# Two-block decoder trunk with retention, memory attention and dilated attention

A Trainium2 kernel in Tile, and a series of changes to it. Each change is traced through the code, then its result is given.

The kernel splits fp32 weights and activations into high and low F32R parts and sums three products per block in PSUM. DMA fills `wraw`, the Scalar and Vector engines write the `wspl` halves, and the Tensor engine accumulates into two-bank tiles `acc0` to `acc2`. Attention steps take one bank each through `bank()`, from tag `att` or the first half of an `acc2` tile. Python generators in `pending` and `woven` interleave attention, splitting and the `strassen` products with the dense loops. Tile derives all ordering from tile accesses and from the slots of each tag.

## The inputs

The reference program's inputs, by name, type and shape:

~~~text
x: float32 [1, 256, 2048]
mem: float32 [1, 256, 2048]
norm_a: float32 [1, 2048]
w_in_a: float32 [1, 2048, 8192]
w_out_a: float32 [1, 3072, 2048]
norm_b: float32 [1, 2048]
w_in_b: float32 [1, 2048, 10240]
w_out_b: float32 [1, 3072, 2048]
w_mem_kv: float32 [2, 2048, 2048]
mem_norm_g: float32 [2048]
kv_norm_g: float32 [2048]
w_kv: float32 [2048, 12288]
final_norm_g: float32 [2048]
~~~

## The kernel

This version passes the check below.

~~~python
from collections import deque
from contextlib import ExitStack
import concourse.bass as bass
import concourse.tile as tile
from concourse import mybir
from concourse._compat import with_exitstack
from concourse.masks import make_identity
F32 = mybir.dt.float32
F32R = mybir.dt.float32r
AF = mybir.ActivationFunctionType
ALU = mybir.AluOpType
AX = mybir.AxisListType
P = 128
D = 2048
S = 256
KT = D // P
EPS = 1e-6
ISQ = float(128.0) ** -0.5
AHEAD = 100
RAW = 6
BIG = 30
SPL = 5
@with_exitstack
def yoco_trunk_kernel(
    ctx: ExitStack,
    tc: tile.TileContext,
    x, xt, memt,
    w_ac, w_ar, w_oa, w_b, w_ob, w_mk, w_mv, w_kc, w_vs,
    g_a, g_b, g_mem, g_kv, g_f,
    rope, decay, mask, out,
):
    nc = tc.nc
    pe, act, dve, pool, sp = nc.tensor, nc.scalar, nc.vector, nc.gpsimd, nc.sync
    const = ctx.enter_context(tc.tile_pool(name="const", bufs=1))
    big = ctx.enter_context(tc.tile_pool(name="big", bufs=BIG))
    wraw = ctx.enter_context(tc.tile_pool(name="wraw", bufs=RAW))
    wspl = ctx.enter_context(tc.tile_pool(name="wspl", bufs=SPL))
    tmp = ctx.enter_context(tc.tile_pool(name="tmp", bufs=2))
    small = ctx.enter_context(tc.tile_pool(name="small", bufs=4))
    psum = ctx.enter_context(tc.tile_pool(name="psum", bufs=1, space=bass.MemoryType.PSUM))
    dram = ctx.enter_context(tc.tile_pool(name="dram", bufs=1, space=bass.MemoryType.DRAM))
    turns = {"acc": 0, "att": 0, "spill": 0}
    woven = deque()
    def big_tile(dt=F32):
        return big.tile([P, 4, 256], dt, name="big")
    def big_pair():
        return big_tile(F32R), big_tile(F32R)
    def cols_pair():
        return [big.tile([P, 2, 2, S], F32R, name="big") for _ in range(2)]
    def xh(part, a):
        return part[a // 2][:, a % 2, 0, :]
    def xl(part, a):
        return part[a // 2][:, a % 2, 1, :]
    def xhl(part, a):
        return part[a // 2][:, a % 2].rearrange("p h s -> p (h s)")
    def flat(t):
        return t.rearrange("p a b -> p (a b)")
    def rows(t):
        return flat(t).rearrange("p (t c) -> p t c", t=2)
    def half(t, i):
        return flat(t)[:, i * 512:(i + 1) * 512]
    def two(ps):
        return ps.rearrange("p (a b) -> p a b", a=2)
    def twice(b):
        return b.unsqueeze(1).to_broadcast([P, 2, S])
    def acc_tile(name=None):
        if name is None:
            name = ("acc0", "acc1")[0 if woven else turns["acc"] % 2]
            turns["acc"] += 1
        return psum.tile([P, 2, 2, S], F32, name=name)
    def bank():
        turns["att"] += 1
        if not woven and turns["att"] % 3 == 0:
            return acc_tile("acc2")[:, 0].rearrange("p h s -> p (h s)")
        return psum.tile([P, 512], F32, name="att", bufs=2)
    def split(hi, lo, src):
        act.copy(hi, src)
        dve.tensor_tensor(lo, src, hi.bitcast(F32), ALU.subtract)
    def mm3(o, ah, al, bh, bl, first, last):
        pe.matmul(o, lhsT=ah, rhs=bh, start=first, stop=False, skip_group_check=True)
        pe.matmul(o, lhsT=ah, rhs=bl, start=False, stop=False, skip_group_check=True)
        pe.matmul(o, lhsT=al, rhs=bh, start=False, stop=last, skip_group_check=True)
    pending = deque()
    def step():
        while pending:
            try:
                next(pending[0])
                return
            except StopIteration:
                pending.popleft()
    def drain():
        while pending:
            step()
    def weave(n=1):
        for _ in range(n):
            while woven:
                try:
                    next(woven[0])
                    break
                except StopIteration:
                    woven.popleft()
    gain = const.tile([P, 4, KT], F32, name="gain")
    GA, GB, GM, GK = range(4)
    act.dma_start(out=gain[:, GM, :], in_=g_mem)
    warm = small.tile([P, 2], F32, name="warm", bufs=1)
    dve.memset(warm, 0.0)
    act.activation(warm, warm, AF.Tanh)
    ones = const.tile([P, P], F32, name="ones")
    dve.memset(ones, 1.0)
    warm_ps = bank()
    for _ in range(10):
        pe.matmul(warm_ps[:, 0:P], lhsT=ones, rhs=ones, start=True, stop=True)
    ident = const.tile([P, P], F32, name="ident")
    make_identity(nc, ident)
    mhalf = const.tile([P, 2], F32, name="mhalf")
    dve.memset(mhalf, -0.5)
    for i, g in ((GA, g_a), (GB, g_b), (GK, g_kv)):
        pool.dma_start(out=gain[:, i, :], in_=g)
    rope_t = const.tile([P, 2, S], F32, name="rope_t")
    pool.dma_start(out=rope_t, in_=rope)
    mask_t = const.tile([P, 2, 512], F32, name="mask_t")
    pool.dma_start(out=mask_t, in_=mask)
    class Norm:
        def __init__(self, name):
            self.name = name
            self.n = 0
        def add(self, src):
            for i in range(src.shape[-1] // 512):
                sq = tmp.tile([P, 512], F32, name="sm")
                act.activation(sq, src[:, i * 512:(i + 1) * 512], AF.Square)
                for a in range(2):
                    sv = sq[:, a * S:(a + 1) * S]
                    if self.n == 0:
                        self.sq = const.tile([P, S], F32, name="sqsum")
                        dve.tensor_copy(self.sq, sv)
                    else:
                        dve.tensor_tensor(self.sq, self.sq, sv, ALU.add)
                    self.n += 1
                yield
        def finish(self):
            for _ in range(4):
                yield
            ps = bank()
            for t in range(2):
                pe.matmul(ps[:, t:t + 1], lhsT=self.sq[:, t * P:(t + 1) * P], rhs=ones[:, 0:1],
                          start=(t == 0), stop=(t == 1), skip_group_check=True)
            self.rstd(ps[:, 0:2])
            for _ in range(3):
                yield
            self.spread()
        def rstd(self, ss):
            self.r = const.tile([P, 2], F32, name=f"r_{self.name}")
            dve.tensor_scalar(self.r, ss, 1.0 / D, EPS, ALU.mult, ALU.add)
            pool.tensor_tensor(self.r, self.r, mhalf, ALU.pow)
        def spread(self):
            ps = bank()
            for t in range(2):
                dg = tmp.tile([P, 512], F32, name="p")[:, 0:P]
                dve.tensor_scalar(dg, ident, self.r[:, t:t + 1], None, ALU.mult)
                pe.matmul(ps[:, t * P:(t + 1) * P], lhsT=ones, rhs=dg, start=(t == 0), stop=(t == 1), skip_group_check=True)
            self.b = const.tile([P, S], F32, name="nb", bufs=2)
            act.copy(self.b, ps[:, 0:S])
        def factors(self):
            nm = self.name
            self.bh = const.tile([P, S], F32, name="nbh")
            dve.tensor_scalar(self.bh, self.b, 0.5, None, ALU.mult)
            for f, v in (("hr", 0.5), ("sc", 1.0 / 16.0), ("nsc", -1.0 / 16.0), ("nsd", -ISQ)):
                o = const.tile([P, 2], F32, name=f"{f}_{nm}")
                dve.tensor_scalar(o, self.r, v, None, ALU.mult)
                setattr(self, f, o)
    class SplitCols:
        def __init__(self, src, g):
            self.src, self.g, self.raw, self.parts = src, g, {}, {}
        def load(self, i):
            if i not in self.raw:
                self.raw[i] = big_tile()
                sp.dma_start(out=self.raw[i], in_=self.src[:, i])
            return self.raw[i]
        def halves(self, i):
            if i not in self.parts:
                rv = self.load(i)
                self.parts[i] = part = cols_pair()
                for a in range(4):
                    gs = gain[:, self.g, 4 * i + a:4 * i + a + 1]
                    act.activation(xh(part, a), rv[:, a, :], AF.Copy, scale=gs)
                    dve.scalar_tensor_tensor(xl(part, a), rv[:, a, :], gs, xh(part, a).bitcast(F32), ALU.mult, ALU.subtract)
                    yield
        def __getitem__(self, i):
            for _ in self.halves(i):
                pass
            return self.parts[i]
    class SplitMix:
        def __init__(self):
            self.m, self.parts = {}, {}
        def tile(self, j):
            self.m[j] = big_tile()
            return self.m[j]
        def halves(self, j):
            if j not in self.parts:
                self.parts[j] = part = cols_pair()
                for i in range(2):
                    split(part[i][:, :, 0, :], part[i][:, :, 1, :], self.m[j][:, 2 * i:2 * i + 2, :])
                    yield
        def __getitem__(self, j):
            for _ in self.halves(j):
                pass
            return self.parts[j]
    def split_weights(raw, g, k0, n, wh, wl):
        with tc.high_priority(AHEAD):
            if g is None:
                split(wh, wl, raw)
                return
            w = 1024 // n
            for i in range(n):
                cs = slice(i * w, (i + 1) * w)
                gs = gain[:, g, k0 + i:k0 + i + 1]
                act.activation(wh[:, cs], raw[:, cs], AF.Copy, scale=gs)
                dve.scalar_tensor_tensor(wl[:, cs], raw[:, cs], gs, wh[:, cs].bitcast(F32), ALU.mult, ALU.subtract)
    def weights(src, g, k0, n, keep=False):
        raw = wraw.tile([P, 1024], F32, name="raw")
        sp.dma_start(out=raw, in_=src)
        if keep:
            wh, wl = flat(big_tile(F32R)), flat(big_tile(F32R))
        else:
            wh = wspl.tile([P, 1024], F32R, name="wh")
            wl = wspl.tile([P, 1024], F32R, name="wl")
        split_weights(raw, g, k0, n, wh, wl)
        w = 1024 // n
        return [(wh[:, i * w:(i + 1) * w], wl[:, i * w:(i + 1) * w]) for i in range(n)]
    def dense_cols_first(xs, xsrc, w, evict):
        ps = [acc_tile(), acc_tile()]
        for j in range(4):
            xs.raw[j] = big_tile()
            raw = [wraw.tile([P, 1024], F32, name="raw") for _ in range(2)]
            for a in range(4):
                cs = slice(a * S, (a + 1) * S)
                us = slice((a % 2) * 512, (a % 2) * 512 + 512)
                sp.dma_start(out=xs.raw[j][:, a, :], in_=xsrc[:, j, a, :])
                sp.dma_start(out=raw[a // 2][:, us].rearrange("p (i c) -> p i c", i=2), in_=w[0, :, j, :, cs].rearrange("i p c -> p i c"))
            halves = xs.halves(j)
            for u in range(2):
                wt = wspl.tile([P, 1024], F32R, name="wh")
                lt = wspl.tile([P, 1024], F32R, name="wl")
                for b in range(2):
                    a = 2 * u + b
                    us = slice(b * 512, (b + 1) * 512)
                    next(halves, None)
                    split(wt[:, us], lt[:, us], raw[u][:, us])
                    wh, wl = wt[:, us], lt[:, us]
                    part = xs.parts[j]
                    first, last = j == 0 and a == 0, j == 3 and a == 3
                    for ct in range(4):
                        c2 = slice(ct * P, (ct + 1) * P)
                        o = ps[ct // 2][:, ct % 2]
                        pe.matmul(o.rearrange("p h s -> p (h s)"), lhsT=wh[:, c2], rhs=xhl(part, a),
                                  start=first, stop=False, skip_group_check=True)
                        pe.matmul(o[:, 0, :], lhsT=wl[:, c2], rhs=xh(part, a), start=False, stop=last, skip_group_check=True)
            for _ in halves:
                pass
        for i in range(2):
            evict(i, ps[i])
    def dense_cols(xs, w, c, evict, g=None, name=None):
        for i in range(2):
            if woven and i:
                ps = [psum.tile([P, 512], F32, name="att", bufs=2).rearrange("p (c h s) -> p c h s", c=1, h=2) for _ in range(2)]
                at = [p[:, 0] for p in ps]
            else:
                ps = acc_tile(name if i == 0 else None)
                at = [ps[:, ct] for ct in range(2)]
            for j in range(4):
                part = xs[j]
                for a, (wh, wl) in enumerate(weights(w[c, i, j], g, 4 * j, 4)):
                    first, last = j == 0 and a == 0, j == 3 and a == 3
                    for ct in range(2):
                        cs = slice(ct * P, (ct + 1) * P)
                        pe.matmul(at[ct].rearrange("p h s -> p (h s)"), lhsT=wh[:, cs], rhs=xhl(part, a),
                                  start=first, stop=False, skip_group_check=True)
                        pe.matmul(at[ct][:, 0, :], lhsT=wl[:, cs], rhs=xh(part, a),
                                  start=False, stop=last, skip_group_check=True)
                    if a % 2:
                        step()
                weave((2, 2, 1, 0)[j])
            if woven:
                with tc.high_priority(AHEAD // 2):
                    evict(i, ps)
                weave(3)
            else:
                evict(i, ps)
    def combine(raw, out):
        for jj in range(2):
            x11, x21 = raw[jj][:, :, 0:P], raw[jj][:, :, P:S]
            x12, x22 = raw[jj + 2][:, :, 0:P], raw[jj + 2][:, :, P:S]
            last = {}
            for name, u, v in ((5, x21, x22), (7, x21, x11), (6, x11, 5), (3, x12, 6)):
                d = tmp.tile([P, 4, P], F32, name=("sm", "p")[name % 2 if name != 5 else 0])
                dve.tensor_tensor(d, u, last.get(v) if isinstance(v, int) else v, ALU.subtract)
                last[name] = d
                t = big.tile([P, 2, 4, P], F32R, name="big")
                split(t[:, 0], t[:, 1], d)
                out[name, jj] = t
                yield
    def strassen(parts, comb, w, done, banks=[]):
        if not banks:
            t1, t2 = acc_tile("acc1"), acc_tile("acc2")
            banks.extend(t[:, i].rearrange("p h s -> p (h s)") for t in (t1, t2) for i in range(2))
        def own(kh, t):
            return lambda kt: (xh(parts[2 * kh + kt // 4], kt % 4)[:, t * P:(t + 1) * P], xl(parts[2 * kh + kt // 4], kt % 4)[:, t * P:(t + 1) * P])
        def com(n):
            return lambda kt: (comb[n, kt // 4][:, 0, kt % 4, :], comb[n, kt // 4][:, 1, kt % 4, :])
        def load(q, d):
            t = wraw.tile([P, 1024], F32, name="raw")
            sp.dma_start(out=t, in_=w[q, d])
            return t
        def ahead(f, *args):
            with tc.high_priority(AHEAD):
                f(*args)
        def product(ps, src, x, d, start, stop):
            wh = wspl.tile([P, 1024], F32R, name="wh")
            wl = wspl.tile([P, 1024], F32R, name="wl")
            ahead(split, wh, wl, src)
            for i in range(2):
                h, l = x(2 * d + i)
                cs = slice(i * 512, (i + 1) * 512)
                first, last = start and i == 0, stop and i == 1
                pe.matmul(ps, lhsT=h, rhs=wh[:, cs], start=first, stop=False, skip_group_check=True)
                pe.matmul(ps, lhsT=h, rhs=wl[:, cs], start=False, stop=False, skip_group_check=True)
                pe.matmul(ps, lhsT=l, rhs=wh[:, cs], start=False, stop=last, skip_group_check=True)
        b0, b1, b2, b3 = banks
        banks[:3] = [b2, b0, b1]
        keep = []
        o1, o2 = rows(big_tile()), rows(big_tile())
        for d in range(4):
            w11, w12, w22 = (load(q, d) for q in range(3))
            s1, s2 = flat(big_tile()), flat(big_tile())
            ahead(dve.tensor_tensor, s1, w11, w12, ALU.add)
            ahead(dve.tensor_tensor, w12, w12, w22, ALU.add)
            ahead(dve.tensor_tensor, s2, s1, w22, ALU.add)
            keep.append(s2)
            f, l = d == 0, d == 3
            product(b0, w12, com(7), d, f, l)
            if l:
                with tc.high_priority(2 * AHEAD):
                    c7 = tmp.tile([P, 512], F32, name="p12")
                    act.copy(c7, b0)
            yield
            product(b1, s1, com(5), d, f, l)
            if l:
                with tc.high_priority(2 * AHEAD):
                    c5 = tmp.tile([P, 512], F32, name="p")
                    act.copy(c5, b1)
            yield
            product(b2, w22, com(3), d, f, l)
            yield
            product(b3, w11, own(0, 0), d, f, l)
            if l:
                with tc.high_priority(2 * AHEAD):
                    dve.tensor_tensor(c5, c5, b3, ALU.subtract)
                    dve.tensor_tensor(o1[:, 1, :], b3, c7, ALU.subtract)
                    dve.tensor_tensor(o2[:, 0, :], b2, c5, ALU.add)
                    dve.tensor_tensor(o2[:, 1, :], c7, c5, ALU.add)
            yield
        for d in range(4):
            w21, s2 = load(3, d), keep[d]
            f, l = d == 0, d == 3
            product(b0, s2, com(6), d, f, l)
            if l:
                with tc.high_priority(2 * AHEAD):
                    for o, op in ((o2[:, 0, :], ALU.add), (o2[:, 1, :], ALU.add), (o1[:, 1, :], ALU.subtract)):
                        dve.tensor_tensor(o, o, b0, op)
            yield
            ahead(dve.tensor_tensor, s2, s2, w21, ALU.add)
            product(b1, s2, own(1, 1), d, f, l)
            if l:
                with tc.high_priority(2 * AHEAD):
                    dve.tensor_tensor(o1[:, 1, :], o1[:, 1, :], b1, ALU.add)
            yield
            product(b3, w21, own(1, 0), d, False, l)
            if l:
                with tc.high_priority(2 * AHEAD):
                    act.copy(o1[:, 0, :], b3)
                    done(o1, o2)
            yield
    def dense(xs, w, c, g=None, order=(0, 1, 2, 3), both=None, after=None):
        pt = acc_tile().rearrange("p t h s -> p t (h s)")
        ps = [pt[:, t, :] for t in range(2)]
        n = 4 * len(order)
        k = 0
        late = []
        def row_part(t, part, a, wh, wl, first, last):
            ts = slice(t * P, (t + 1) * P)
            pe.matmul(ps[t], lhsT=xh(part, a)[:, ts], rhs=wh, start=first, stop=False)
            pe.matmul(ps[t], lhsT=xh(part, a)[:, ts], rhs=wl, start=False, stop=False)
            pe.matmul(ps[t], lhsT=xl(part, a)[:, ts], rhs=wh, start=False, stop=last)
        for j in order:
            if len(order) > 4 and j == order[-1]:
                drain()
            part = xs[j]
            for u in range(2):
                keep = both is not None and k >= both
                for a, (wh, wl) in enumerate(weights(w[c, j, u], g, 4 * j + 2 * u, 2, keep), 2 * u):
                    first, last = k == 0, k == n - 1
                    k += 1
                    row_part(0, part, a, wh, wl, first, last)
                    if keep:
                        late.append((1, part, a, wh, wl, first, last))
                    else:
                        row_part(1, part, a, wh, wl, first, last)
                    step()
                    if len(order) > 4 and k % 2 == 0:
                        step()
        if after is not None:
            after(ps[0])
        for args in late:
            row_part(*args)
        return ps
    def fold(out, ps, f=1.0):
        o = two(out)
        parts = [(o[:, c:c + 1], p) for c, p in enumerate(ps)] if isinstance(ps, list) else [(o, ps)]
        for v, p in parts:
            if f == 1.0:
                act.copy(v, p[:, :, 1, :])
                dve.tensor_tensor(v, p[:, :, 0, :], v, ALU.add)
            else:
                act.activation(v, p[:, :, 1, :], AF.Copy, scale=f)
                dve.scalar_tensor_tensor(v, p[:, :, 0, :], f, v, ALU.mult, ALU.add)
    def cols_plain(*job):
        o = big_tile()
        dense_cols(*job[:3], lambda i, ps: fold(half(o, i), ps), *job[3:])
        return o
    def cols_plain2(*job):
        h, l = big_pair()
        def evict(i, ps):
            s_ = tmp.tile([P, 512], F32, name="sm")
            fold(s_, ps)
            split(half(h, i), half(l, i), s_)
        dense_cols(*job[:3], evict, *job[3:])
        return h, l
    def cols_scaled(b, *job, name=None):
        o = big_tile()
        def evict(i, ps):
            fold(half(o, i), ps)
            if b is not None:
                scale_half(o, i, b)
        dense_cols(*job[:3], evict, *job[3:], name=name)
        return o
    def scale_half(o, i, b):
        dve.tensor_tensor(two(half(o, i)), two(half(o, i)), twice(b), ALU.mult)
    def split_big(o):
        h, l = big_pair()
        split(flat(h), flat(l), flat(o))
        return h, l
    def rows_scaled(ps, r):
        o = rows(big_tile())
        for t in range(2):
            act.activation(o[:, t, :], ps[t], AF.Copy, scale=r[:, t:t + 1])
        return o
    def rows_scaled2(ps, r):
        h, l = big_pair()
        h, l = rows(h), rows(l)
        for t in range(2):
            act.activation(h[:, t, :], ps[t], AF.Copy, scale=r[:, t:t + 1])
            dve.scalar_tensor_tensor(l[:, t, :], ps[t], r[:, t:t + 1], h[:, t, :].bitcast(F32), ALU.mult, ALU.subtract)
        return h, l
    def gate_rows(ps, hr):
        o = rows(big_tile())
        for t in range(2):
            act.activation(o[:, t, :], ps[t], AF.Tanh, scale=hr[:, t:t + 1])
            dve.scalar_tensor_tensor(o[:, t, :], o[:, t, :], 1.0, ps[t], ALU.add, ALU.mult)
        return o
    def gate_cols(bh, *job):
        o = big_tile()
        def evict(i, ps):
            hv = half(o, i)
            fold(hv, ps, 0.5 if bh is None else 1.0)
            if bh is not None:
                dve.tensor_tensor(two(hv), two(hv), twice(bh), ALU.mult)
            th = tmp.tile([P, 512], F32, name="sm")
            act.activation(th, hv, AF.Tanh)
            dve.scalar_tensor_tensor(hv, th, 1.0, hv, ALU.add, ALU.mult)
        dense_cols(*job[:3], evict, *job[3:])
        return o
    def rotary(cosr, sinr, *job):
        h, l = big_pair()
        def evict(i, ps):
            z = tmp.tile([P, 512], F32, name="p12")
            fold(z, ps)
            s_ = two(z)
            a = tmp.tile([P, 2, S], F32, name="p")
            b = tmp.tile([P, 2, S], F32, name="sm")
            dve.tensor_tensor(a, s_, twice(cosr), ALU.mult)
            dve.tensor_tensor(b[0:64], s_[64:128], twice(sinr)[64:128], ALU.mult)
            dve.tensor_tensor(b[64:128], s_[0:64], twice(sinr)[0:64], ALU.mult)
            dve.tensor_tensor(flat(a), flat(a), flat(b), ALU.add)
            split(half(h, i), half(l, i), flat(a))
        dense_cols(*job[:3], evict, *job[3:])
        return h, l
    def mem_attention(q, k, v, gt, nrm, m):
        ph, pl = big_pair()
        ps_p = {}
        def scores(t):
            ts = slice(t * P, (t + 1) * P)
            ps = bank()
            for hd in range(2):
                for dt in range(2):
                    i = 2 * hd + dt
                    mm3(ps[:, hd * S:(hd + 1) * S], q[0][:, i, ts], q[1][:, i, ts], k[0][:, i, :], k[1][:, i, :], i == 0, i == 3)
            mx = small.tile([P, 2], F32, name="mx")
            dve.reduce_max(mx, two(ps), AX.X)
            nm = small.tile([P, 2], F32, name="nm")
            dve.tensor_scalar(nm, mx, nrm.nsc[:, t:t + 1], None, ALU.mult)
            p = tmp.tile([P, 512], F32, name="p")
            ls = small.tile([P, 2], F32, name="ls")
            for hd in range(2):
                act.activation(p[:, hd * S:(hd + 1) * S], ps[:, hd * S:(hd + 1) * S], AF.Exp,
                               bias=nm[:, hd:hd + 1], scale=nrm.sc[:, t:t + 1], accum_out=ls[:, hd:hd + 1])
            rl = small.tile([P, 2], F32, name="rl")
            dve.reciprocal(rl, ls)
            for hd in range(2):
                hs = slice(hd * S, (hd + 1) * S)
                dve.tensor_scalar(p[:, hs], p[:, hs], rl[:, hd:hd + 1], None, ALU.mult)
            ps_p[t] = p
        def turn(t):
            pt = bank()
            for i in range(4):
                pe.transpose(pt[:, i * P:(i + 1) * P], ps_p[t][:, i * P:(i + 1) * P], ident)
            pv = pt.rearrange("p (a b) -> p a b", a=4)
            ts = slice(t * P, (t + 1) * P)
            split(ph[:, :, ts], pl[:, :, ts], pv)
        def mixed(hd):
            po = bank()
            for dt in range(2):
                cs = slice(hd * S + dt * P, hd * S + (dt + 1) * P)
                for mt in range(2):
                    mm3(po[:, dt * S:(dt + 1) * S], v[0][:, mt, cs], v[1][:, mt, cs], ph[:, 2 * hd + mt, :], pl[:, 2 * hd + mt, :],
                        dt == 0 and mt == 0, dt == 1 and mt == 1)
            dve.tensor_tensor(half(m, hd), po, half(gt, hd), ALU.mult)
        scores(0)
        yield
        scores(1)
        yield
        yield
        turn(0)
        yield
        turn(1)
        yield
        yield
        mixed(0)
        yield
        mixed(1)
        yield
    def retention(h0, u, q, k, v, gt, hr, m):
        sd, mx = {}, {}
        def scores(i):
            dc = tmp.tile([P, 512], F32, name="sm")
            sp.dma_start(out=dc, in_=decay[h0 + i])
            ps = bank()
            for kt in range(2):
                ks = slice(kt * P, (kt + 1) * P)
                mm3(ps[:, kt * S:(kt + 1) * S], k[0][:, u + i, ks], k[1][:, u + i, ks], q[0][:, u + i, :], q[1][:, u + i, :], kt == 0, kt == 1)
            s = tmp.tile([P, 512], F32, name="p")
            dve.tensor_tensor(s, ps, dc, ALU.mult)
            sh = tmp.tile([P, 2, S], F32R, name="ph")
            sl = tmp.tile([P, 2, S], F32R, name="pl")
            split(flat(sh), flat(sl), s)
            sd[i] = (sh, sl)
        def values(i):
            sh, sl = sd[i]
            es = slice(i * S, (i + 1) * S)
            po = bank()
            for t in range(2):
                ts = slice(t * P, (t + 1) * P)
                for kt in range(2):
                    mm3(po[:, t * S:(t + 1) * S], sh[:, kt, ts], sl[:, kt, ts], v[0][:, kt, es], v[1][:, kt, es],
                        t == 0 and kt == 0, t == 1 and kt == 1)
            sq = small.tile([P, 2], F32, name="sq")
            junk = tmp.tile([P, 512], F32, name="sm")
            for t in range(2):
                act.activation(junk[:, t * S:(t + 1) * S], po[:, t * S:(t + 1) * S], AF.Square, accum_out=sq[:, t:t + 1])
            cf = small.tile([P, 2], F32, name="cf")
            dve.tensor_scalar(cf, sq, 1.0 / 256.0, EPS, ALU.mult, ALU.add)
            pool.tensor_tensor(cf, cf, mhalf[:, 0:2], ALU.pow)
            dve.tensor_tensor(cf, cf, hr, ALU.mult)
            mx[i] = tmp.tile([P, 512], F32, name="p12")
            for t in range(2):
                dve.scalar_tensor_tensor(mx[i][:, t * S:(t + 1) * S], po[:, t * S:(t + 1) * S], cf[:, t:t + 1], gt[:, t, es],
                                         ALU.mult, ALU.mult)
        def turn(i):
            ps = bank()
            for dt in range(2):
                for t in range(2):
                    pe.transpose(ps[:, dt * S + t * P:dt * S + (t + 1) * P], mx[i][:, t * S + dt * P:t * S + (dt + 1) * P], ident)
            act.copy(half(m, i), ps)
        scores(0)
        yield
        scores(1)
        yield
        yield
        values(0)
        yield
        values(1)
        yield
        yield
        turn(0)
        yield
        turn(1)
        yield
    def dilated(q, k, v, gt, nsd, m):
        ps_p, pt_ = {}, {}
        def scores(hd, t):
            ts = slice(t * P, (t + 1) * P)
            ps = bank()
            mm3(ps[:, 0:S], q[0][0][:, hd, ts], q[0][1][:, hd, ts], k[0][0][:, hd, :], k[0][1][:, hd, :], True, False)
            for i in (1, 2):
                pe.matmul(ps[:, P + i * P:2 * P + i * P], lhsT=q[i][:, hd, ts], rhs=k[i][:, hd, ts],
                          start=False, stop=(i == 2), skip_group_check=True)
            sm = tmp.tile([P, 512], F32, name="sm")
            mn = small.tile([P, 1], F32, name="mn")
            dve.tensor_tensor_reduce(out=sm, in0=ps, in1=mask_t[:, t, :], scale=nsd[:, t:t + 1], scalar=3.0e38,
                                     op0=ALU.add, op1=ALU.min, accum_out=mn)
            p = tmp.tile([P, 512], F32, name="p")
            ls = small.tile([P, 1], F32, name="ls1")
            act.activation(p, sm, AF.Exp, bias=mn, scale=-1.0, accum_out=ls)
            rl = small.tile([P, 1], F32, name="rl1")
            dve.reciprocal(rl, ls)
            dve.tensor_scalar(p, p, rl, None, ALU.mult)
            ps_p[hd, t] = p
        def turn(hd, t):
            ts = slice(t * P, (t + 1) * P)
            if t == 0:
                pt_[hd] = (tmp.tile([P, 2, S], F32R, name="ph"), tmp.tile([P, 2, S], F32R, name="pl"),
                           tmp.tile([P, 2, S], F32, name="p12"))
            ph, pl, p12 = pt_[hd]
            pt = bank()
            for i in range(4):
                pe.transpose(pt[:, i * P:(i + 1) * P], ps_p[hd, t][:, i * P:(i + 1) * P], ident)
            pv = pt.rearrange("p (a b) -> p a b", a=4)
            split(ph[:, :, ts], pl[:, :, ts], pv[:, 0:2, :])
            act.copy(p12[:, :, ts], pv[:, 2:4, :])
        def mixed(hd):
            hs = slice(hd * P, (hd + 1) * P)
            ph, pl, p12 = pt_[hd]
            po = bank()[:, 0:S]
            for kt in range(2):
                mm3(po, v[0][0][:, kt, hs], v[0][1][:, kt, hs], ph[:, kt, :], pl[:, kt, :], kt == 0, False)
            for i in (1, 2):
                for t in range(2):
                    ts = slice(t * P, (t + 1) * P)
                    pe.matmul(po[:, ts], lhsT=v[i][:, t, hs], rhs=p12[:, i - 1, ts], start=False, stop=(i == 2 and t == 1),
                              skip_group_check=True)
            dve.tensor_tensor(m[:, hd, :], po, gt[:, hd, :], ALU.mult)
        units = [(hd, t) for hd in range(4) for t in range(2)]
        for n in range(len(units) + 4):
            if n < len(units):
                scores(*units[n])
                yield
            if 0 <= n - 1 < len(units):
                hd, t = units[n - 1]
                turn(hd, t)
                yield
            if n >= 3 and n % 2 == 1 and (n - 3) // 2 < 4:
                mixed((n - 3) // 2)
                yield
    def turn_cols(xr, yt):
        for i in range(2):
            ps = bank()
            for ct in range(2):
                for t in range(2):
                    cs = slice((2 * i + ct) * P, (2 * i + ct + 1) * P)
                    pe.transpose(ps[:, ct * S + t * P:ct * S + (t + 1) * P], xr[:, t, cs], ident)
            act.copy(half(yt, i), ps)
            yield
    class Scaled:
        def __init__(self, g):
            self.g, self.src, self.raw, self.parts, self.gens = g, {}, {}, {}, {}
        def start(self, j):
            self.gens[j] = self.make(j)
            return self.gens[j]
        def make(self, j):
            self.raw[j] = big_tile()
            self.parts[j] = part = cols_pair()
            for i in range(2):
                for a in (2 * i, 2 * i + 1):
                    gs = gain[:, self.g, 4 * j + a:4 * j + a + 1]
                    dve.tensor_scalar(self.raw[j][:, a, :], self.src[j][:, a, :], gs, None, ALU.mult)
                split(part[i][:, :, 0, :], part[i][:, :, 1, :], self.raw[j][:, 2 * i:2 * i + 2, :])
                yield
        def __getitem__(self, j):
            for _ in self.gens[j]:
                pass
            return self.parts[j]
    def spill(t):
        d = dram.tile([P, 1024], F32, name=f"spill{turns['spill']}")
        turns["spill"] += 1
        pool.dma_start(out=d, in_=t)
        return d
    def fetch(d):
        t = big_tile()
        pool.dma_start(out=flat(t), in_=d)
        return t
    n_m, n_x = Norm("m"), Norm("x")
    ms = SplitCols(memt, GM)
    xs = SplitCols(xt, GA)
    def stats_m():
        for i in range(4):
            yield from n_m.add(flat(ms.raw[i]))
        yield from n_m.finish()
        yield
        for i in range(2):
            scale_half(mk0, i, n_m.b)
            yield
        mk_a.append(split_big(mk0))
        yield
    def stats_x():
        for i in range(4):
            yield from n_x.add(flat(xs.raw[i]))
        yield from n_x.finish()
        yield
        n_x.factors()
        dve.tensor_tensor(cosr, cosr, n_x.b, ALU.mult)
        dve.tensor_tensor(sinr, sinr, n_x.b, ALU.mult)
        yield
        for i in range(4):
            yield from xs.halves(i)
    mk_a = []
    cosr, sinr = rope_t[:, 0, :], rope_t[:, 1, :]
    mk0 = big_tile()
    dense_cols_first(ms, memt, w_mk[0, 0:1], lambda i, ps: fold(half(mk0, i), ps))
    pending.append(stats_m())
    mk1 = cols_scaled(None, ms, w_mk[0], 1, name="acc2")
    drain()
    for i in range(2):
        scale_half(mk1, i, n_m.b)
    mk_a.append(split_big(mk1))
    def load_x():
        for i in range(4):
            xs.load(i)
            for _ in range(4):
                yield
    pending.append(load_x())
    pending.append(stats_x())
    mv_a = [rows_scaled2(dense(ms, w_mv[0], c), n_m.r) for c in range(2)]
    drain()
    mix = SplitMix()
    for c in range(2):
        mq = cols_plain2(xs, w_ac, 4 + c)
        gm = gate_cols(n_x.bh, xs, w_ac, 6 + c)
        pending.append(mem_attention(mq, mk_a[c], mv_a[c], gm, n_x, mix.tile(4 + c)))
        pending.append(mix.halves(4 + c))
    for hg in range(2):
        qT = rotary(cosr, sinr, xs, w_ac, hg)
        kT = rotary(cosr, sinr, xs, w_ac, 2 + hg)
        for u in range(2):
            m = 2 * hg + u
            v = rows_scaled2(dense(xs, w_ar, m), n_x.r)
            gt = gate_rows(dense(xs, w_ar, 4 + m), n_x.hr)
            pending.append(retention(2 * m, 2 * u, qT, kT, v, gt, n_x.hr, mix.tile(m)))
            pending.append(mix.halves(m))
    x1, x1d = [], []
    yk, yb = Scaled(GK), Scaled(GB)
    ms2 = SplitCols(memt, GM)
    part = const.tile([P, 2, 4], F32, name="part")
    ORDER = (4, 5, 0, 1, 2, 3)
    for c in range(4):
        xr = rows(big_tile())
        sp.dma_start(out=xr, in_=x[:, :, c * 512:(c + 1) * 512])
        if c > 1:
            pending.append(ms2.halves(2 * c - 4))
            pending.append(ms2.halves(2 * c - 3))
        ps = dense(mix, w_oa, c, order=ORDER)
        for t in range(2):
            dve.tensor_tensor(xr[:, t, :], xr[:, t, :], ps[t], ALU.add)
            junk = tmp.tile([P, 512], F32, name="sm")
            act.activation(junk, xr[:, t, :], AF.Square, accum_out=part[:, t, c:c + 1])
        x1d.append(spill(xr.rearrange("p t c -> p (t c)")))
        x1.append(xr)
    n_y = Norm("y")
    for f, v in (("sc", 1.0 / 16.0), ("nsc", -1.0 / 16.0), ("nsd", -ISQ)):
        o = const.tile([P, 2], F32, name=f"{f}_y")
        dve.memset(o, v)
        setattr(n_y, f, o)
    comb = {}
    def make_y():
        ss = small.tile([P, 2], F32, name="ss")
        dve.tensor_reduce(ss, part, AX.X, ALU.add)
        n_y.rstd(ss)
        yield
        for c in range(4):
            for t in range(2):
                act.activation(x1[c][:, t, :], x1[c][:, t, :], AF.Copy, scale=n_y.r[:, t:t + 1])
            yield
            yk.src[c] = yb.src[c] = big_tile()
            yield from turn_cols(x1[c], yk.src[c])
            yield from yk.start(c)
    pending.append(make_y())
    mk_b = [spill(flat(cols_scaled(n_m.b, ms2, w_mk[1], c))) for c in range(2)]
    mv_b = [spill(rows_scaled(dense(ms2, w_mv[1], c), n_m.r).rearrange("p t c -> p (t c)")) for c in range(2)]
    drain()
    kd, vd = {}, {}
    def done(p):
        def f(o1, o2):
            for n, o in ((2 * p, o1), (2 * p + 1, o2)):
                vd[n // 4, n % 4] = spill(o.rearrange("p t c -> p (t c)"))
        return f
    pending.append(combine(yk.raw, comb))
    for i in range(3):
        for hg in range(4):
            kd[i, hg] = spill(flat(cols_plain(yk, w_kc, 4 * i + hg)))
            if not kd.keys() - {(0, 0)}:
                drain()
                for p in range(6):
                    woven.append(strassen(yk, comb, w_vs[p], done(p)))
    while woven:
        weave()
    mkb2, mvb2 = {}, {}
    def split_big_rows(o):
        h, l = big_pair()
        split(flat(h), flat(l), flat(o))
        return rows(h), rows(l)
    def split_kv(c):
        mkb2[c] = split_big(fetch(mk_b[c]))
        yield
        mvb2[c] = split_big_rows(fetch(mv_b[c]))
        yield
    for j in range(4):
        pending.append(yb.start(j))
    mix = SplitMix()
    for c in range(2):
        pending.append(split_kv(c))
        mq = cols_plain2(yb, w_b, 16 + c)
        drain()
        gm = gate_cols(None, yb, w_b, 18 + c)
        pending.append(mem_attention(mq, mkb2[c], mvb2[c], gm, n_y, mix.tile(4 + c)))
    for hg in range(4):
        q, k, v = [], [], []
        for i in range(3):
            q.append((cols_plain2 if i == 0 else cols_plain)(yb, w_b, 4 * i + hg))
            kk = fetch(kd[i, hg])
            k.append(split_big(kk) if i == 0 else kk)
            vv = fetch(vd[i, hg])
            v.append(split_big_rows(vv) if i == 0 else rows(vv))
        if hg == 3:
            pending.append(mix.halves(4))
            pending.append(mix.halves(5))
        gt = gate_cols(None, yb, w_b, 12 + hg)
        pending.append(dilated(q, k, v, gt, n_y.nsd, mix.tile(hg)))
    x1 = [rows(fetch(d)) for d in x1d]
    part2 = const.tile([P, 2, 4], F32, name="part")
    def finish_chunk(c, t, ps):
        y = x1[c][:, t, :]
        dve.tensor_tensor(y, y, ps, ALU.add)
        junk = tmp.tile([P, 512], F32, name="sm")
        act.activation(junk, y, AF.Square, accum_out=part2[:, t, c:c + 1])
    def gain_chunk(c, t, gf):
        y = x1[c][:, t, :]
        dve.tensor_tensor(y, y, gf, ALU.mult)
    def finish_rows(t, gf):
        ss = small.tile([P, 1], F32, name="ss1")
        dve.tensor_reduce(ss, part2[:, t, :], AX.X, ALU.add)
        r = small.tile([P, 1], F32, name="rf")
        dve.tensor_scalar(r, ss, 1.0 / D, EPS, ALU.mult, ALU.add)
        pool.tensor_tensor(r, r, mhalf[:, 0:1], ALU.pow)
        gain_chunk(3, t, gf)
        for c in range(4):
            y = x1[c][:, t, :]
            if c % 2:
                act.activation(y, y, AF.Copy, scale=r)
            else:
                dve.tensor_scalar(y, y, r, None, ALU.mult)
            sp.dma_start(out=out[:, t, c * 512:(c + 1) * 512], in_=y)
    for c in range(4):
        gf = tmp.tile([P, 512], F32, name="p12")
        sp.dma_start(out=gf, in_=g_f[0:1, c * 512:(c + 1) * 512].broadcast_to([P, 512]))
        if c < 3:
            ps = dense(mix, w_ob, c, order=ORDER)
            for t in range(2):
                finish_chunk(c, t, ps[t])
                gain_chunk(c, t, gf)
        else:
            def first_half(ps0):
                finish_chunk(3, 0, ps0)
                finish_rows(0, gf)
            ps = dense(mix, w_ob, c, order=ORDER, both=12, after=first_half)
            finish_chunk(3, 1, ps[1])
            finish_rows(1, gf)
def _perm(np):
    t = np.arange(S)
    p = (t % 4) * 64 + ((t // 4) % 4) * 16 + t // 16
    order = np.empty(S, np.int64)
    order[p] = t
    return order
def _tables(np):
    f = np.float32
    t = _perm(np)
    inv = (f(1.0) / (f(10000.0) ** np.linspace(0.0, 1.0, 64, dtype=f))).astype(f)
    ang = t.astype(f)[:, None] * inv[None, :]
    c, s = np.cos(ang).T.astype(f), np.sin(ang).T.astype(f)
    rope = np.empty((P, 2, S), f)
    rope[:64, 0], rope[64:, 0] = c, c
    rope[:64, 1], rope[64:, 1] = s, -s
    rel = t[None, :] - t[:, None]
    lg = np.log1p(-(f(2.0) ** (f(-5.0) - np.arange(8, dtype=f)))).astype(np.float64)
    dec = np.where(rel >= 0, np.exp(np.maximum(rel, 0)[None] * lg[:, None, None]), 0.0) * 128.0 ** -0.5
    decay = dec.astype(f).reshape(8, 2, P, S).transpose(0, 2, 1, 3)
    d = t[:, None] - t[None, :]
    ok = [(d >= 0) & (d <= 128)] + [(d >= 0) & (d % n == 0) for n in (4, 16)]
    mask = np.empty((P, 2, 512), f)
    for tt in range(2):
        r = slice(tt * P, (tt + 1) * P)
        mask[:, tt, 0:256] = np.where(ok[0][r], 0.0, -1e30)
        for i in (1, 2):
            mask[:, tt, P + i * P:2 * P + i * P] = np.where(ok[i][r, r], 0.0, -1e30)
    return rope, np.ascontiguousarray(decay), mask
_ORDER = ["x", "xt", "memt", "w_ac", "w_ar", "w_oa", "w_b", "w_ob", "w_mk", "w_mv", "w_kc", "w_vs",
          "g_a", "g_b", "g_mem", "g_kv", "g_f", "rope", "decay", "mask"]
def kernel(x, mem, norm_a, w_in_a, w_out_a, norm_b, w_in_b, w_out_b, w_mem_kv, mem_norm_g, kv_norm_g, w_kv, final_norm_g):
    import numpy as np
    import concourse.bacc as bacc
    from concourse.bass_utils import run_bass_kernel_spmd
    order = _perm(np)
    def cat(w, *spans):
        w = np.asarray(w)
        return np.concatenate([w[:, a:b] for a, b in spans], axis=1)
    def rblocks(w):
        w = np.asarray(w)
        k, c = w.shape
        return w.reshape(k // 512, 2, 2, P, c // 512, 512).transpose(4, 0, 1, 3, 2, 5).reshape(c // 512, k // 512, 2, P, 1024)
    def sblocks(w):
        w = np.asarray(w)
        k, c = w.shape
        w = w.reshape(2, k // 512, 2, P, c // 1024, 2, 512).transpose(4, 0, 5, 1, 3, 2, 6)
        return np.stack([w[:, 0, 0], w[:, 0, 1], w[:, 1, 1], w[:, 1, 0]], axis=1).reshape(c // 1024, 4, k // 512, P, 1024)
    def cblocks(w):
        w = np.asarray(w)
        k, c = w.shape
        return w.reshape(k // 512, 4, P, c // 512, 2, S).transpose(3, 4, 0, 2, 1, 5).reshape(c // 512, 2, k // 512, P, 1024)
    def token_rows(a):
        return a.reshape(2, P, D).transpose(1, 0, 2)
    def token_cols(a):
        return a.T.reshape(4, 4, P, S).transpose(2, 0, 1, 3)
    def col_gain(g):
        return np.asarray(g).reshape(KT, P).T
    xp, mp = np.asarray(x)[0][order], np.asarray(mem)[0]
    rope, decay, mask = _tables(np)
    data = {
        "x": token_rows(xp), "xt": token_cols(xp), "memt": token_cols(mp),
        "w_ac": cblocks(cat(w_in_a[0], (0, 2048), (6144, 8192))), "w_ar": rblocks(cat(w_in_a[0], (2048, 6144))),
        "w_oa": rblocks(w_out_a[0]), "w_b": cblocks(w_in_b[0]), "w_ob": rblocks(w_out_b[0]),
        "w_mk": np.stack([cblocks(cat(w_mem_kv[i], (0, 1024))) for i in range(2)]),
        "w_mv": np.stack([rblocks(cat(w_mem_kv[i], (1024, 2048))) for i in range(2)]),
        "w_kc": cblocks(cat(w_kv, (0, 2048), (4096, 6144), (8192, 10240))),
        "w_vs": sblocks(cat(w_kv, (2048, 4096), (6144, 8192), (10240, 12288))),
        "g_a": col_gain(norm_a[0]), "g_b": col_gain(norm_b[0]), "g_mem": col_gain(mem_norm_g), "g_kv": col_gain(kv_norm_g),
        "g_f": np.asarray(final_norm_g).reshape(1, D), "rope": rope, "decay": decay, "mask": mask,
    }
    nc = bacc.Bacc("TRN2", target_bir_lowering=False, num_devices=1, dynamic_dma_scratch_size=4096)
    arrays, args = {}, []
    for name in _ORDER:
        a = np.ascontiguousarray(data[name])
        arrays[f"in_{name}_dram"] = a
        args.append(nc.dram_tensor(f"in_{name}_dram", a.shape, mybir.dt.from_np(a.dtype), kind="ExternalInput").ap())
    args.append(nc.dram_tensor("out_0_dram", (P, 2, D), F32, kind="ExternalOutput").ap())
    with tile.TileContext(nc) as tc:
        yoco_trunk_kernel(tc, *args)
    r = run_bass_kernel_spmd(nc, [arrays], core_ids=[0])
    got = r.results[0]["out_0_dram"].transpose(1, 0, 2).reshape(S, D)
    res = np.empty_like(got)
    res[order] = got
    return res[None]
~~~

## The check

Each version is built for the chip and then run in the instruction-level simulator with its race detector on. The run must end, and the outputs must be finite and agree with the reference within bounds. A version can fail by a data race (a PSUM bank conflict among them), a semaphore race, a deadlock, NaN or inf, wrong values, a read of memory that it has not written, or a refusal by the build. The simulator fills memory that was never written with NaN and refuses most reads of bytes that still belong to an earlier tile. Tile gives a tile its slot at its first write; tiles of one tag take their slots in the order in which the code first writes them, while other ready work may be reordered; a deadlock over slots is found when the kernel is built.

## Change 1, to the kernel above

~~~diff
--- before.py
+++ after.py
@@ -64,15 +64,22 @@
     def twice(b):
         return b.unsqueeze(1).to_broadcast([P, 2, S])
     def acc_tile(name=None):
+        if woven or name == "acc2":
+            halves_left.clear()
         if name is None:
-            name = ("acc0", "acc1")[0 if woven else turns["acc"] % 2]
+            name = (("acc0", "acc1"), ("acc0", "acc3"))[bool(woven)][turns["acc"] % 2]
             turns["acc"] += 1
         return psum.tile([P, 2, 2, S], F32, name=name)
+    halves_left = []
     def bank():
-        turns["att"] += 1
-        if not woven and turns["att"] % 3 == 0:
-            return acc_tile("acc2")[:, 0].rearrange("p h s -> p (h s)")
-        return psum.tile([P, 512], F32, name="att", bufs=2)
+        if woven:
+            halves_left.clear()
+            return acc_tile("acc3")[:, 0].rearrange("p h s -> p (h s)")
+        if not halves_left:
+            turns["att"] += 1
+            t = psum.tile([P, 2, 2, S], F32, name=("acc2", "acc3")[turns["att"] % 2])
+            halves_left.extend(t[:, i].rearrange("p h s -> p (h s)") for i in range(2))
+        return halves_left.pop(0)
     def split(hi, lo, src):
         act.copy(hi, src)
         dve.tensor_tensor(lo, src, hi.bitcast(F32), ALU.subtract)
~~~

The change has `bank()` hand out halves of `acc2` and `acc3`, clears `halves_left` inside `acc_tile` and `bank`, and alternates woven accumulators between `acc0` and `acc3`, leaving `dense_cols` and `fold` as they are. Two things are to be checked: whether all tags still requested from `psum` fit its eight banks together, and whether no stale half is used once `mk1` or `strassen` takes `acc2`.

`psum` is asked for five tags. `dense_cols_first` takes `acc0` and `acc1`, and `bank()` alternates `acc2` and `acc3`; each tile is `[P, 2, 2, S]` in `F32`, 4 KiB per partition or two banks. The untouched `dense_cols` keeps `if woven and i:`, reached once six `strassen` jobs are in `woven`, and asks for `psum.tile([P, 512], F32, name="att", bufs=2)`, two slots of one bank. The sum is 4 × 2 + 2 = 10 banks. The Trainium skill, "PSUM — Partial Sum Buffer", gives eight banks of 2 KiB, so the pool cannot be placed.

At the second place, `acc_tile` clears `halves_left` for `mk1` because `name == "acc2"`, and for `strassen` because `woven` is filled, so no stale half is popped.

The pool is sized inside the kernel function and slots are scheduled on leaving the `TileContext`, so the banks stop the build before any slot is scheduled.

Verdict: the build refuses it.

Result: the version was refused by the build.

~~~text
ValueError: Not enough space for pool "psum" with 20 kb per partition, max_allocated=0 in MemoryType.PSUM. There was 8 banks left
  Pool allocated at kernel.py:40
  line 970, in kernel: yoco_trunk_kernel(tc, *args)
~~~

## Change 2, to the kernel above

~~~diff
--- before.py
+++ after.py
@@ -65,14 +65,17 @@
         return b.unsqueeze(1).to_broadcast([P, 2, S])
     def acc_tile(name=None):
         if name is None:
-            name = ("acc0", "acc1")[0 if woven else turns["acc"] % 2]
+            name = (("acc0", "acc1"), ("acc0", "acc3"))[bool(woven)][turns["acc"] % 2]
             turns["acc"] += 1
         return psum.tile([P, 2, 2, S], F32, name=name)
+    halves_left = []
     def bank():
-        turns["att"] += 1
-        if not woven and turns["att"] % 3 == 0:
-            return acc_tile("acc2")[:, 0].rearrange("p h s -> p (h s)")
-        return psum.tile([P, 512], F32, name="att", bufs=2)
+        if not halves_left:
+            name = "acc3" if woven else ("acc2", "acc3")[turns["att"] % 2]
+            turns["att"] += 1
+            t = acc_tile(name)
+            halves_left.extend(t[:, i].rearrange("p h s -> p (h s)") for i in range(2))
+        return halves_left.pop(0)
     def split(hi, lo, src):
         act.copy(hi, src)
         dve.tensor_tensor(lo, src, hi.bitcast(F32), ALU.subtract)
~~~

The change has `bank()` hand out both halves of an `acc2` or `acc3` tile through `halves_left` and lets woven `acc_tile` calls alternate `acc0` and `acc3`, leaving `dense_cols` untouched. Two things are to be checked: whether the `acc2` tile begun by `warm_ps` can be released for `mk1`'s named `acc2` tile, and whether every tag that `psum` serves fits in eight banks.

`turns["att"]` starts at 0, so `warm_ps` is half 0 of an `acc2` tile and half 1 stays in `halves_left`. `n_m.finish()` pops it during `mk1`. Its matmuls read `self.sq` and `ones`, `rstd` reads the sums, and none of them needs `mk1`. That tile can be released for `mk1`.

The tags `acc0`, `acc1`, `acc2` and `acc3` each hold one `[P, 2, 2, S]` tile in `F32`, 4 KiB per partition, two banks. `dense_cols` still runs `if woven and i:` and asks for `name="att", bufs=2`, two more banks. Ten banks are wanted where the Trainium skill, "PSUM — Partial Sum Buffer", lists eight, so the pool does not fit.

A second fault remains. Before `strassen`, 49 `bank()` calls open 25 tiles, the last an `acc2` tile whose half 1 is popped only by a `mem_attention` after the woven loop, while `strassen` needs `acc2`. The pool is sized inside the kernel function, before slots are scheduled on leaving the `TileContext`, so the space is refused first.

Verdict: the build refuses it.

Result: the version was refused by the build.

~~~text
ValueError: Not enough space for pool "psum" with 20 kb per partition, max_allocated=0 in MemoryType.PSUM. There was 8 banks left
  Pool allocated at kernel.py:40
  line 966, in kernel: yoco_trunk_kernel(tc, *args)
~~~

## Change 3, to the kernel above

~~~diff
--- before.py
+++ after.py
@@ -259,29 +259,24 @@
                 pass
         for i in range(2):
             evict(i, ps[i])
-    def dense_cols(xs, w, c, evict, g=None, name=None):
+    def dense_cols(xs, w, c, evict, g=None):
         for i in range(2):
-            if woven and i:
-                ps = [psum.tile([P, 512], F32, name="att", bufs=2).rearrange("p (c h s) -> p c h s", c=1, h=2) for _ in range(2)]
-                at = [p[:, 0] for p in ps]
-            else:
-                ps = acc_tile(name if i == 0 else None)
-                at = [ps[:, ct] for ct in range(2)]
+            ps = acc_tile()
             for j in range(4):
                 part = xs[j]
                 for a, (wh, wl) in enumerate(weights(w[c, i, j], g, 4 * j, 4)):
                     first, last = j == 0 and a == 0, j == 3 and a == 3
                     for ct in range(2):
                         cs = slice(ct * P, (ct + 1) * P)
-                        pe.matmul(at[ct].rearrange("p h s -> p (h s)"), lhsT=wh[:, cs], rhs=xhl(part, a),
+                        pe.matmul(ps[:, ct].rearrange("p h s -> p (h s)"), lhsT=wh[:, cs], rhs=xhl(part, a),
                                   start=first, stop=False, skip_group_check=True)
-                        pe.matmul(at[ct][:, 0, :], lhsT=wl[:, cs], rhs=xh(part, a),
+                        pe.matmul(ps[:, ct, 0, :], lhsT=wl[:, cs], rhs=xh(part, a),
                                   start=False, stop=last, skip_group_check=True)
                     if a % 2:
                         step()
                 weave((2, 2, 1, 0)[j])
             if woven:
-                with tc.high_priority(AHEAD // 2):
+                with tc.high_priority(2 * AHEAD):
                     evict(i, ps)
                 weave(3)
             else:
@@ -414,15 +409,12 @@
             row_part(*args)
         return ps
     def fold(out, ps, f=1.0):
-        o = two(out)
-        parts = [(o[:, c:c + 1], p) for c, p in enumerate(ps)] if isinstance(ps, list) else [(o, ps)]
-        for v, p in parts:
-            if f == 1.0:
-                act.copy(v, p[:, :, 1, :])
-                dve.tensor_tensor(v, p[:, :, 0, :], v, ALU.add)
-            else:
-                act.activation(v, p[:, :, 1, :], AF.Copy, scale=f)
-                dve.scalar_tensor_tensor(v, p[:, :, 0, :], f, v, ALU.mult, ALU.add)
+        if f == 1.0:
+            act.copy(two(out), ps[:, :, 1, :])
+            dve.tensor_tensor(two(out), ps[:, :, 0, :], two(out), ALU.add)
+        else:
+            act.activation(two(out), ps[:, :, 1, :], AF.Copy, scale=f)
+            dve.scalar_tensor_tensor(two(out), ps[:, :, 0, :], f, two(out), ALU.mult, ALU.add)
     def cols_plain(*job):
         o = big_tile()
         dense_cols(*job[:3], lambda i, ps: fold(half(o, i), ps), *job[3:])
@@ -435,13 +427,13 @@
             split(half(h, i), half(l, i), s_)
         dense_cols(*job[:3], evict, *job[3:])
         return h, l
-    def cols_scaled(b, *job, name=None):
+    def cols_scaled(b, *job):
         o = big_tile()
         def evict(i, ps):
             fold(half(o, i), ps)
             if b is not None:
                 scale_half(o, i, b)
-        dense_cols(*job[:3], evict, *job[3:], name=name)
+        dense_cols(*job[:3], evict, *job[3:])
         return o
     def scale_half(o, i, b):
         dve.tensor_tensor(two(half(o, i)), two(half(o, i)), twice(b), ALU.mult)
@@ -726,7 +718,7 @@
     mk0 = big_tile()
     dense_cols_first(ms, memt, w_mk[0, 0:1], lambda i, ps: fold(half(mk0, i), ps))
     pending.append(stats_m())
-    mk1 = cols_scaled(None, ms, w_mk[0], 1, name="acc2")
+    mk1 = cols_scaled(None, ms, w_mk[0], 1)
     drain()
     for i in range(2):
         scale_half(mk1, i, n_m.b)
@@ -793,7 +785,11 @@
             yield from yk.start(c)
     pending.append(make_y())
     mk_b = [spill(flat(cols_scaled(n_m.b, ms2, w_mk[1], c))) for c in range(2)]
-    mv_b = [spill(rows_scaled(dense(ms2, w_mv[1], c), n_m.r).rearrange("p t c -> p (t c)")) for c in range(2)]
+    mv_b = []
+    for c in range(2):
+        if c:
+            pending.append(combine(yk.raw, comb))
+        mv_b.append(spill(rows_scaled(dense(ms2, w_mv[1], c), n_m.r).rearrange("p t c -> p (t c)")))
     drain()
     kd, vd = {}, {}
     def done(p):
~~~

The change uses only `acc_tile()` in `dense_cols`, raises the woven `evict` priority, unnames `mk1`'s accumulator, and queues an additional `combine` during the second `mv_b` job. Two things are to be checked: whether both `combine` runs find `yk.raw` complete and enough `big` slots, and whether successive woven halves can share `acc0` while `strassen` holds `acc1` and `acc2`, without a circular wait.

`step()` advances only `pending[0]`, so the first `combine` runs behind `make_y`, whose 21 yields end within the 32 steps of the two `mk_b` jobs. `yk.raw` then has its four tiles. Long-lived `big` tiles are `yk.raw` 4, `yk.parts` 8, `yb.src` 4 and `ms2.parts` 8, 24 of 30. Each `t` of this run is released after its `split`, because the second run overwrites every `comb` entry. That run finds `ms2.parts` gone, gives its 8 yields in the 16 steps of the first `cols_plain`, and `drain()` precedes the filling of `woven`.

With `woven` filled, `acc_tile()` always names `acc0`; `strassen` writes `acc1` and `acc2` through `banks`. A half's `fold` needs its own matmuls and one `big` slot. `big` holds `yk.parts` 8, `yb.src` 4, `comb` 8, `keep` 4, `s1` 1, `o1` and `o2` 2 and the evicted tile 1: 28 of 30. The next half therefore waits only for code before it. The raised priority adds no dependency, so no circle forms.

Verdict: it passes the check.

Result: the version passed the check.

## Change 4, on top of change 3

~~~diff
--- before.py
+++ after.py
@@ -276,7 +276,7 @@
                         step()
                 weave((2, 2, 1, 0)[j])
             if woven:
-                with tc.high_priority(2 * AHEAD):
+                with tc.high_priority(AHEAD // 2):
                     evict(i, ps)
                 weave(3)
             else:
@@ -785,11 +785,7 @@
             yield from yk.start(c)
     pending.append(make_y())
     mk_b = [spill(flat(cols_scaled(n_m.b, ms2, w_mk[1], c))) for c in range(2)]
-    mv_b = []
-    for c in range(2):
-        if c:
-            pending.append(combine(yk.raw, comb))
-        mv_b.append(spill(rows_scaled(dense(ms2, w_mv[1], c), n_m.r).rearrange("p t c -> p (t c)")))
+    mv_b = [spill(rows_scaled(dense(ms2, w_mv[1], c), n_m.r).rearrange("p t c -> p (t c)")) for c in range(2)]
     drain()
     kd, vd = {}, {}
     def done(p):
~~~

The change lowers the woven `evict` priority in `dense_cols` to `AHEAD // 2` and builds `mv_b` in one comprehension, without queueing `combine` there. Two things are to be checked: whether the remaining `combine` fills every `comb` entry before `strassen` reads it, and whether `evict` at that priority still frees `acc0` and obtains its `big` slots without a circular wait against the woven `strassen` work.

`combine` stores names 5, 7, 6 and 3 for `jj` 0 and 1, eight entries. `strassen` asks for `com(7)`, `com(5)`, `com(3)` and `com(6)` with `kt` from 0 to 7, so `kt // 4` is 0 or 1 and every key exists. `make_y` is exhausted by the `drain()` before `kd`, so `yk.raw` is whole. The 8 yields fit the 16 steps of the first `cols_plain`, and another `drain()` comes before `woven.append`. Tile orders each product behind the `split` that wrote its tile.

Weight splits run at `AHEAD`, 100, above `evict` at 50. They can go ahead of a `fold`, but the next half's matmuls cannot start while `acc0` is held, so those splits stop when the five `wh` slots are full. `fold` takes no `wh` slot. It needs finished matmuls and one `big` slot: `yk.parts` 8, `yb.src` 4, `comb` 8 and `strassen`'s 7 leave three of 30. `strassen` never needs `acc0`, so `fold` runs, `acc0` is freed and the next half starts.

Verdict: it passes the check.

Result: the version passed the check.
